# A change to a kernel

A Trainium2 kernel in raw Bass. Each change is traced through the code before it is run; then its result is given, and at the end why.

## The inputs

From the reference program:

~~~python
D_MODEL = 1024
BATCH = 1
SEQ = 512
DEPTH = 2
DEC_BATCH = 1
DEC_SEQ = 32
PAST_LEN = 1024
CHUNK = 64
N_EVEN = (DEPTH + 1) // 2
N_ODD = DEPTH // 2
EPS = 1e-6
A_CHUNK = 128
A_WIDTH = D_MODEL // 2
A_HEADS = 4
A_GROUP = A_WIDTH // A_HEADS
B_HEAD_DIM = 64
B_Q_HEADS = (D_MODEL // 2) // B_HEAD_DIM
B_KV_HEADS = 2
B_GROUPS = B_Q_HEADS // B_KV_HEADS
B_WINDOW = 128
B_WIN_CHUNKS = B_WINDOW // CHUNK
B_QW = B_Q_HEADS * B_HEAD_DIM
B_KW = B_KV_HEADS * B_HEAD_DIM
ROPE_DIMS = B_HEAD_DIM // 4
ROPE_THETA = 500000.0
AB_IN = 2 * A_WIDTH + B_QW + 2 * B_KW
AB_OUT = A_WIDTH + B_QW
C_WINDOWS = (2, 4, 8, 16)
C_GROUPS = len(C_WINDOWS)
C_GROUP = D_MODEL // C_GROUPS
C_HIST = max(C_WINDOWS) - 1
D_FF = -(-8 * D_MODEL // (3 * 256)) * 256
kernel_name = 'hybrid_streaming_encoder_step'
_drawn_inputs = setup_inputs
def setup_inputs(seed: int = 0) -> dict:
    key = jax.random.key(seed)
    ks = jax.random.split(key, 18)
    f32 = jnp.float32
    nrm = lambda k, shape, s: jax.random.normal(k, shape, f32) * s
    return {
        'x_prompt': nrm(ks[0], (BATCH, SEQ, D_MODEL), 1.0),
        'x_sample': nrm(ks[1], (DEC_BATCH, DEC_SEQ, D_MODEL), 1.0),
        'cache_b_k': nrm(ks[2], (N_EVEN, DEC_BATCH, B_WINDOW, B_KV_HEADS, B_HEAD_DIM), 1.0),
        'cache_b_v': nrm(ks[3], (N_EVEN, DEC_BATCH, B_WINDOW, B_KV_HEADS, B_HEAD_DIM), 1.0),
        'state_c_pool': nrm(ks[4], (N_ODD, DEC_BATCH, C_HIST, D_MODEL), 1.0),
        'norm_g': 1.0 + nrm(ks[5], (DEPTH, 4, D_MODEL), 0.05),
        'ab_w_in': nrm(ks[6], (N_EVEN, D_MODEL, AB_IN), D_MODEL ** -0.5),
        'a_ln_g': 1.0 + nrm(ks[7], (N_EVEN, A_WIDTH), 0.05),
        'a_ln_b': nrm(ks[8], (N_EVEN, A_WIDTH), 0.02),
        'a_ws': nrm(ks[9], (N_EVEN, A_HEADS, A_CHUNK, A_CHUNK), A_CHUNK ** -0.5),
        'a_bs': 1.0 + nrm(ks[10], (N_EVEN, A_HEADS, A_CHUNK), 0.05),
        'b_sinks': nrm(ks[11], (N_EVEN, B_Q_HEADS), 0.5),
        'ab_w_out': nrm(ks[12], (N_EVEN, AB_OUT, D_MODEL), AB_OUT ** -0.5),
        'c_w': nrm(ks[13], (N_ODD, C_GROUPS, C_GROUP, C_GROUP), C_GROUP ** -0.5),
        'c_scale': 1.0 + nrm(ks[14], (N_ODD, D_MODEL), 0.05),
        'ffn_w_in': nrm(ks[15], (DEPTH, D_MODEL, 2 * D_FF), D_MODEL ** -0.5),
        'ffn_w_out': nrm(ks[16], (DEPTH, D_FF, D_MODEL), D_FF ** -0.5),
    }
def setup_inputs(seed=0):
    import zlib
    import numpy as np
    out = dict(_drawn_inputs(seed))
    spreads = {}
    factors = {'a_ln_b': 2.956, 'b_sinks': 8.0}
    for name, (base, spread) in spreads.items():
        noise = np.random.default_rng([zlib.crc32(name.encode()), seed]).standard_normal(out[name].shape)
        drawn = base * np.exp(spread * noise) if base else spread * noise
        out[name] = __import__('jax').numpy.asarray(drawn.astype(out[name].dtype))
    for name, factor in factors.items():
        out[name] = (out[name] * factor).astype(out[name].dtype)
    return out
~~~

## The kernel

This version passes the check below. Parts that the changes do not touch are left out, as marked.

~~~python
from contextlib import ExitStack
import concourse.bass as bass
import numpy as np
from concourse import mybir
F32 = mybir.dt.float32
F32R = mybir.dt.float32r
ACT = mybir.ActivationFunctionType
ALU = mybir.AluOpType
AX = mybir.AxisListType
P = 128
D = 1024
KC = D // P
SEQ, DEC, PAST = 512, 32, 1024
TOK = SEQ + DEC
HALF = TOK // 2
DFF = 2816
FC = DFF // P
# ... lines 18 to 22 left out
NQ, NKV = 8, 2
ROPE, THETA = 16, 500000.0
# ... lines 25 to 29 left out
SCALE = HD ** -0.5
TILES = [(t * P, P) for t in range(SEQ // P)] + [(SEQ, DEC)]
NT = len(TILES)
STEP = P - HIST
POOL_TILES = [(t * STEP, min(P, TOK - t * STEP)) for t in range(-(-SEQ // STEP))]
POOL_OUT = [(t0 + (HIST if t0 else 0), t0 + n) for t0, n in POOL_TILES]
TAIL, TAIL_SEQ = POOL_TILES[-1][1], SEQ - POOL_TILES[-1][0]
# ... lines 37 to 39 left out
PIECES = ((0, 6), (6, 12), (12, 17), (17, 22))
MIXER_STORES = (5, 7)
U_STEPS = (3, 3, 2, 3, 3, 2, 3, 3, 2, 4, 4)
U_THROUGH = (2, 5, 8)
# ... lines 44 to 52 stand in the diff
U_IN = 0
U_OUT = U_IN + 14
U_FI = (U_OUT + KC, U_OUT + KC + 2 * FC + 4 * KC + 2)
U_FO = (U_FI[0] + 2 * FC, U_FI[1] + 2 * FC)
U_C = U_FO[0] + 4 * KC
U_END = U_FO[1] + 4 * KC
# ... lines 59 to 62 left out
    for base in U_FO:
# ... lines 64 to 84 left out
def pooling_matrices():
# ... lines 86 to 89 left out
    first, later, last = [], [], []
# ... lines 91 to 99 left out
def build(nc, x_prompt, x_sample, cache_k, cache_v, state, norm_g, ab_w_in, ln_g, ln_b, a_ws, a_bs, b_sinks,
          ab_w_out, c_w, c_scale, ffn_w_in, ffn_w_out, constants,
          y_p, y_s, bk_p, bv_p, cp_p, bk_s, bv_s, cp_s, av_s):
    with ExitStack() as ctx:
        def sb(name, shape, dt=F32, scope=ctx):
            return scope.enter_context(nc.sbuf_tensor(name, shape, dt))
        def sem(name):
            return ctx.enter_context(nc.semaphore(name))
        ps = ctx.enter_context(nc.psum_tensor("ps", [P, 8 * 512], F32))
        def flat(b, c0, n, p=P):
            return ps[0:p, b * 512 + c0:b * 512 + c0 + n]
        def pair(b):
            return ps[:, b * 512:(b + 2) * 512].rearrange("p (b n) -> p b n", b=2)[:, :, 0:HALF]
        def frames(b):
            return slice(b * HALF, (b + 1) * HALF)
        def quarter(k):
            return tmp[:, k % 2, frames(k // 2 % 2)]
        def halves(ap):
            return ap.rearrange("p (b n) -> p b n", b=2)
        h = sb("h", [P, KC, TOK])
        xhi = sb("xhi", [P, KC, TOK], F32R)
# ... lines 121 to 126 left out
        r_post = sb("r_post", [P, TOK])
        r_pre = sb("r_pre", [P, TOK])
        acc_post = sb("acc_post", [P, TOK])
        acc_pre = sb("acc_pre", [P, TOK])
        tmp = sb("tmp", [P, 2, TOK])
        tmp2 = sb("tmp2", [P, 2, TOK])
        ident = sb("ident", [P, P])
# ... lines 134 to 136 left out
        rstd = sb("rstd", [P, 6])
# ... lines 138 to 140 left out
        def gain(layer, j, k):
            c = (layer * 4 + j) * KC + k
            return gains[:, c:c + 1]
# ... lines 144 to 184 left out
        with ExitStack() as ffn:
            mhi = sb("mhi", [P, FC, TOK], F32R, ffn)
            mlo = sb("mlo", [P, FC, TOK], F32R, ffn)
        with ExitStack() as pool_scope:
            h_tok = sb("h_tok", [P, NT, D], F32, pool_scope)
            z_pool = sb("z_pool", [P, KC, TOK], F32, pool_scope)
            pool_out = sb("pool_out", [P, D], F32, pool_scope)
            gain_diag = sb("gain_diag", [P, KC, P], F32, pool_scope)
# ... lines 193 to 196 left out
        with ExitStack() as end:
            y_tok = sb("y_tok", [P, NT, D], F32, end)
        w_loaded = [sem(f"w_loaded{i}") for i in range(NRAW)]
        w_hi, w_lo, w_used = sem("w_hi"), sem("w_lo"), sem("w_used")
# ... lines 201 to 206 left out
        gains_turned, gains_ready = sem("gains_turned"), sem("gains_ready")
        x_turned, x_squared = sem("x_turned"), sem("x_squared")
        h_first_even, h_first_odd = sem("h_first_even"), sem("h_first_odd")
        ws_turned, wm_ready, kc_turned, kc_ready = sem("ws_turned"), sem("wm_ready"), sem("kc_turned"), sem("kc_ready")
# ... lines 211 to 217 stand in the diff
        ln_rstd_ready, va_normed, va_scaled, va_ready = sem("ln_rstd_ready"), sem("va_normed"), sem("va_scaled"), sem("va_ready")
        v_evacuated, rope_swapped, rope_sined, rope_cosined = sem("v_evacuated"), sem("rope_swapped"), sem("rope_sined"), sem("rope_cosined")
        rope_done, k_s_ready, k_turned, k_out_ready = sem("rope_done"), sem("k_s_ready"), sem("k_turned"), sem("k_out_ready")
        gate_done, gate_biased, sinks_ready = sem("gate_done"), sem("gate_biased"), sem("sinks_ready")
        scored, s_masked, topped, peaked = sem("scored"), sem("s_masked"), sem("topped"), sem("peaked")
        shifted, sink_shifted, exp_done, summed = sem("shifted"), sem("sink_shifted"), sem("exp_done"), sem("summed")
        den_ready, rden_ready, p_ready = sem("den_ready"), sem("rden_ready"), sem("p_ready")
        p_turned, p_t_ready, pv_done, att_hi, att_lo = sem("p_turned"), sem("p_t_ready"), sem("pv_done"), sem("att_hi"), sem("att_lo")
        u_evacuated, u_gelu, ya_ready, ya_hi, ya_lo = sem("u_evacuated"), sem("u_gelu"), sem("ya_ready"), sem("ya_hi"), sem("ya_lo")
        ya_last, v_copied, v_turned, v_ready, rope_scaled = sem("ya_last"), sem("v_copied"), sem("v_turned"), sem("v_ready"), sem("rope_scaled")
# ... lines 228 to 238 stand in the diff
        @block.sync
        def _(sp):
# ... lines 241 to 286 left out
            def load_ffn(layer):
                w_in = ffn_w_in[layer].rearrange("(k p) n -> p k n", p=P)
                w_out = ffn_w_out[layer].rearrange("(c p) n -> p c n", p=P)
                base = U_FI[layer]
# ... lines 291 to 297 left out
                base = U_FO[layer]
# ... lines 299 to 307 left out
            for j in range(2):
                m = U_C + j
                raw_free(m)
                sp.dma_start(tiles(m).rearrange("p (k n) -> p k n", k=4),
                             c_w[0, 2 * j:2 * j + 2].rearrange("g m n -> (g m) n").rearrange("(k p) n -> p k n", p=P))\
# ... lines 313 to 322 stand in the diff
        @block.tensor
        def _(pe):
            def product(out, wh, wl, xh, xl, first, last):
# ... lines 326 to 328 left out
            def one_half(bank, b, m, tile, hi, lo, k, first, last):
                s = m % NSPLIT
                wh, wl = whi[:, s, tile * P:(tile + 1) * P], wlo[:, s, tile * P:(tile + 1) * P]
                return product(flat(bank + b, 0, HALF), wh, wl, hi[:, k, frames(b)], lo[:, k, frames(b)], first, last)
            def both_halves(bank, m, tile, hi, lo, k, first, last):
                for b in range(2):
                    mm = one_half(bank, b, m, tile, hi, lo, k, first, last)
                return mm
            def sum_squares_half(n, b):
                for t, c in enumerate((0, P, HALF - P)):
                    c += b * HALF
                    mm = pe.matmul(flat(6, 3 * b + t, 1), acc_post[:, c:c + P], ones[:, :], start=True, stop=True)
                mm.then_inc(sum_ready, 1)
            def spread_half(n, b):
                pe.wait_ge(rstd_ready, n + 1)
                for t, w in enumerate((P, P, HALF - 2 * P)):
                    lhs, rhs = rstd[:, 3 * b + t:3 * b + t + 1].broadcast_to([P, P]), ident[:, P - w:P]
                    mm = pe.matmul(flat(6, P + t * P, w), lhs, rhs, start=True, stop=True)
# ... lines 347 to 353 stand in the diff
                pe.wait_ge(rstd_ready, n + 1)
                for t, (t0, w) in enumerate(TILES):
                    if n == 0:
                        lhs, rhs = rstd[0:w, t:t + 1].broadcast_to([w, P]), ident[0:w, 0:w]
                    else:
                        lhs, rhs = rstd[:, t:t + 1].broadcast_to([P, P]), ident[:, P - w:P]
                    mm = pe.matmul(flat(6, P + t0, w), lhs, rhs, start=True, stop=True)
                mm.then_inc(rstd_spread, 1)
# ... lines 362 to 560 left out
            def ffn_layer(layer, n_post):
                base = U_FI[layer]
# ... lines 563 to 585 left out
                with pe.Fori(1, FC // 2) as i:
                    for j in range(4):
                        pe.wait_ge(w_lo, i * 4 + (base + j + 1))
                        if j % 2 == 0:
                            pe.wait_ge(gu_scaled, i * 2 + (FC * layer + j // 2 - 1))
                        for k in range(KC):
                            mm = both_halves(2 * j, base + j, k, xhi, xlo, k, k == 0, k == KC - 1)
# ... lines 593 to 601 stand in the diff
                            pe.wait_ge(m_lo, FC * layer + b)
# ... lines 603 to 630 stand in the diff
                    pe.wait_ge(band_act, 1)
                if n >= 2:
                    pe.wait_ge(x_lo, X_POOL + n - 1)
                for t, (a, b) in enumerate(POOL_OUT):
# ... lines 635 to 663 left out
            for e in range(KC):
# ... lines 665 to 686 stand in the diff
                if step:
                    act.wait_ge(w_loaded[m % NRAW], i * (16 * step // NRAW) + loaded(m))
                    act.wait_ge(w_used, i * step + (m - NSPLIT + 1))
                else:
                    act.wait_ge(w_loaded[m % NRAW], loaded(m))
                    if m >= NSPLIT:
                        act.wait_ge(w_used, m - NSPLIT + 1)
                n = unit_columns(m)
                act.activation(whi[:, m % NSPLIT, 0:n], raw[:, m % NRAW, 0:n], ACT.Copy).then_inc(w_hi, 1)
            def root_half(n, b):
                act.wait_ge(sum_ready, n)
                c = slice(3 * b, 3 * b + 3)
                act.activation(rms[:, c], flat(6, 3 * b, 3), ACT.Sqrt, scale=1.0 / D, bias=eps[:, :]).then_inc(rms_ready, 1)
            def keep_spread_half(n, b):
                act.wait_ge(rstd_spread, spreads(n))
                act.activation(r_post[:, frames(b)], flat(6, P, HALF), ACT.Copy).then_inc(r_ready, 1)
            def root(n):
                if n == 0:
                    act.wait_ge(x_squared, NT)
                    src = ssq[:, :]
# ... lines 707 to 713 stand in the diff
                        .then_inc(rms_ready, 1)
                    return
                act.activation(rms[:, 0:NT], src, ACT.Sqrt, scale=1.0 / D, bias=eps[:, :]).then_inc(rms_ready, 1)
            def keep_spread(n, dst):
                act.wait_ge(rstd_spread, spreads(n))
                act.activation(dst[:, :], flat(6, P, TOK), ACT.Copy).then_inc(r_ready, 1)
            def warm(func):
                act.activation(warmed[:, :], eps[:, :], func)
# ... lines 722 to 821 left out
            def evacuate_z(e, out, squares, src, scale=1.0):
                act.activation(out, src, ACT.Copy, scale=scale)
                if e >= 2:
                    act.wait_ge(acc_added, e - 1)
                act.activation(squares, src, ACT.Square, scale=scale).then_inc(z_evacuated, 1)
            def evacuate_out(e):
                d, b = OUT_STEPS[e]
                bank = OUT_BANKS[e % 3]
                if b == 0:
                    act.wait_ge(out_half_done, e - 3)
                else:
                    act.wait_ge(w_used, U_OUT + d + 1)
                if b is None:
# ... lines 835 to 853 stand in the diff
                    hi_part(U_OUT + e)
# ... lines 855 to 862 left out
                keep_spread_half(1, 0)
                split = lambda k: gain(0, 2, k)
                residual_half(0, 0, split, {0: lambda: step(10), 2: lambda: evacuate_out(11), 4: lambda: root_half(2, 1)})
# ... lines 866 to 891 stand in the diff
                warm(ACT.Silu)
                act.wait_ge(out_stored, 16 * MIXER_STORES[layer])
                base = U_FI[layer]
                def tiles_pair(i, following, i2, step2):
                    for f in range(2):
# ... lines 897 to 900 left out
                        act.activation(mhi[:, bass.ds(i * 2 + f, 1), :].rearrange("p o n -> p (o n)"), tmp2[:, 1, :],
                                       ACT.Copy).then_inc(m_hi, 1)
                        hi_part(following + 2 * f + 1, i2, step2)
                with act.Fori(0, FC // 2 - 1) as i:
                    tiles_pair(i, base + 4, i, 4)
# ... lines 906 to 944 stand in the diff
            def pool_evacuate(e, b):
                if b and e % 4 == 3:
                    act.wait_ge(w_used, U_C + e // 4 + 1)
                else:
                    act.wait_ge(pool_done, KC + e - e // 4 + 1 if b else e + 1)
                if b:
                    act.wait_ge(acc_added, Z_BEFORE[2] + KC + e - 1)
                    act.activation(tmp2[:, e % 2, frames(1)], flat(POOL_BANKS[1][e % 4], 0, HALF), ACT.Square,
                                   scale=scale_c(e)).then_inc(z_squared, 1)
# ... lines 954 to 956 left out
            for j in range(len(POOLS) + 1):
                for o in range(2):
                    if j < len(POOLS):
                        n = 2 * j + o
                        act.wait_ge(pooled, n + 1)
                        act.activation(xhi[:, n, :], flat(2 * o, POOL_AT, TOK), ACT.Copy).then_inc(x_hi, 1)
# ... lines 963 to 989 stand in the diff
                dve.wait_ge(w_hi, i * step + (m + 1) if step else m + 1)
                s, n = m % NSPLIT, unit_columns(m)
                dve.tensor_tensor(wlo[:, s, 0:n], raw[:, m % NRAW, 0:n], whi[:, s, 0:n].bitcast(F32), ALU.subtract)\
# ... lines 993 to 1006 stand in the diff
            dve.memset(wm_t[CHUNK:P, :, 0:CHUNK], 0.0)
            dve.memset(v_s[DEC:CHUNK, :], 0.0).then_inc(set_gaps, 1)
# ... lines 1009 to 1044 left out
            half = ROPE // 2
# ... lines 1046 to 1107 left out
            def shift(c):
# ... lines 1109 to 1119 left out
                if c == NCH:
# ... lines 1121 to 1124 left out
                    srcs, scale = [dst[:, g:g + 1, :] for g in range(NKV)], 1.0
# ... lines 1126 to 1173 left out
            def add_squares(s, n, slot, i=0, step=0, b=None):
                n += Z_BEFORE[s]
                if step:
                    dve.wait_ge(z_evacuated, i * step + (n + 1))
                    dve.wait_ge(acc_added, i * step + n)
                else:
                    dve.wait_ge(z_evacuated, n + 1)
                    if n:
                        dve.wait_ge(acc_added, n)
                c = slice(0, TOK) if b is None else frames(b)
                dve.tensor_tensor(acc_post[:, c], acc_post[:, c], tmp2[:, slot, c], ALU.add).then_inc(acc_added, 1)
            def residual_half(s, b, layer, source, between):
                c = frames(b)
                def scale(k):
                    n = H_BEFORE[s] + KC * b + k
                    if n >= 4:
                        dve.wait_ge(h_added, n - 3)
                    dve.tensor_tensor(quarter(k), source[:, k, c], r_post[:, c], ALU.mult).then_inc(half_scaled_dve, 1)
                def lo(k):
                    dve.wait_ge(x_hi, X_FFN[layer] + KC * b + k + 1)
                    dve.scalar_tensor_tensor(xlo[:, k, c], h[:, k, c], gain(layer, 2, k), xhi[:, k, c].bitcast(F32),
                                             ALU.mult, ALU.subtract).then_inc(x_lo, 1)
                scale(0)
# ... lines 1197 to 1210 stand in the diff
                    lo_part(U_OUT + e)
                dve.wait_ge(acc_zeroed, 1)
# ... lines 1213 to 1219 left out
                dve.wait_ge(r_ready, spreads(1))
                residual_half(0, 0, 0, z, {0: lambda: step(10), 2: lambda: add_squares(0, 11, 1, b=1),
                                            4: lambda: invert_half(2, 1)})
# ... lines 1223 to 1240 stand in the diff
                dve.wait_ge(out_stored, 16 * MIXER_STORES[layer])
                base = U_FI[layer]
                fb = FC * layer
# ... lines 1244 to 1264 left out
                base = U_FO[layer]
                s = 2 * layer + 1
                dve.wait_ge(acc_zeroed, s + 1)
                with dve.Fori(0, KC // 2 - 1) as i:
                    for d in range(2):
# ... lines 1270 to 1286 stand in the diff
            dve.wait_ge(acc_zeroed, 3)
            for j in range(len(POOLS) + 1):
                for o in range(2):
                    if j < len(POOLS):
                        c = 2 * j + o
                        dve.wait_ge(x_hi, X_POOL + 2 * j + o + 1)
                        dve.tensor_tensor(xlo[:, c, :], flat(2 * o, POOL_AT, TOK), xhi[:, c, :].bitcast(F32), ALU.subtract)\
                            .then_inc(x_lo, 1)
# ... lines 1295 to 1317 stand in the diff
            pool.memset(ssq[:, :], 1.0)
            pool.memset(ones[:, :], 1.0).then_inc(set_up, 1)
            pool.memset(k_s[:, DEC:CHUNK], 0.0)
# ... lines 1321 to 1342 left out
            for c in range(NCH + 1):
# ... lines 1344 to 1347 left out
                pool.tensor_tensor(p, p, rden[:, b, 0:n].unsqueeze(2).broadcast_to([P, n, w]), ALU.mult).then_inc(p_ready, 1)
            for t in range(AH - 1):
                pool.wait_ge(u_gelu, t + 1)
# ... lines 1351 to 1365 stand in the diff
                        pool.wait_ge(h_added, n - 3)
# ... lines 1367 to 1383 stand in the diff
            pool.tensor_tensor(gain_diag[:, :, :], ident[:, :].unsqueeze(1).broadcast_to([P, KC, P]),
                               gains[:, c:c + KC].unsqueeze(2).broadcast_to([P, KC, P]), ALU.mult).then_inc(diag_ready, 1)
            pool.dma_start(h_tok[TAIL:TAIL + HIST, NT - 1, :], state[0, 0]).then_inc(hist_loaded, 16)
            c = P + 2 * TOK
            for dst in (band_first, band_later, band_last):
                n = 4 * dst.shape[2]
                pool.dma_start(dst[:, :, :].rearrange("p g n -> p (g n)"), constants[:, c:c + n]).then_inc(band_loaded, 16)
# ... lines 1391 to 1401 stand in the diff
            pool.dma_start(cp_p[0, 0], pool_out[TAIL_SEQ - HIST:TAIL_SEQ, :]).then_inc(out_stored, 16)
            pool.dma_start(cp_s[0, 0], pool_out[TAIL - HIST:TAIL, :]).then_inc(out_stored, 16)
            m = U_FI[1] + 2
            pool.wait_ge(w_hi, m + 1)
            pool.wait_ge(w_lo, m)
# ... lines 1407 to 1414 stand in the diff
         (1, 1, DEC, NKV, HD), (1, 1, DEC, NKV, HD), (1, 1, HIST, D), (1, 1, DEC, AH, P)]
# ... lines 1416 to 1431 left out
~~~

## The check

Each version is built for the chip and then run in the instruction-level simulator with its race detector on. The run must end, and the outputs must be finite and agree with the reference within bounds. A version can fail by a data race, a semaphore race, a deadlock, NaN or inf, wrong values, a read of memory that it has not written, or a refusal by the build. The simulator fills memory that was never written with NaN and refuses most reads of bytes that still belong to an earlier tile.

## Change 1, to the kernel above

~~~diff
--- before.py
+++ after.py
@@ -44,9 +44,9 @@
 GATE_BANKS = (0, 2, 4, 0)
 OUT_STEPS = [(d, None) for d in range(4)] + [(d, b) for b in range(2) for d in range(4, KC)]
 OUT_BANKS = (2, 4, 0)
-NORM_POST = (1, 4, 6, 9)
-Z_BEFORE = (0, len(OUT_STEPS), len(OUT_STEPS) + KC, len(OUT_STEPS) + 3 * KC)
-H_BEFORE = (0, 2 * KC, 3 * KC, 5 * KC)
+NORM_POST = (1, 4, 7, 10)
+Z_BEFORE = (0, len(OUT_STEPS), len(OUT_STEPS) + KC + 1, len(OUT_STEPS) + 3 * KC + 1)
+H_BEFORE = (0, 2 * KC, 4 * KC, 6 * KC)
 X_FFN, X_POOL = (KC, 4 * KC), 3 * KC
 POOL_BANKS = ((4, 5), (0, 1, 2, 3))
 SUM_AT, SPREAD_AT = (0, 0), (3, 3)
@@ -211,7 +211,7 @@
         sum_ready, rms_ready, rstd_ready = sem("sum_ready"), sem("rms_ready"), sem("rstd_ready")
         rstd_spread, r_ready = sem("rstd_spread"), sem("r_ready")
         z_evacuated, acc_zeroed, acc_added = sem("z_evacuated"), sem("acc_zeroed"), sem("acc_added")
-        z_scaled, half_scaled_dve, half_scaled_pool = sem("z_scaled"), sem("half_scaled_dve"), sem("half_scaled_pool")
+        half_scaled_dve, half_scaled_pool = sem("half_scaled_dve"), sem("half_scaled_pool")
         h_added, h_squared, pre_added = sem("h_added"), sem("h_squared"), sem("pre_added")
         x_hi, x_lo = sem("x_hi"), sem("x_lo")
         va_gelu, va_stats, va_bn, ln_rms_ready = sem("va_gelu"), sem("va_stats"), sem("va_bn"), sem("ln_rms_ready")
@@ -228,11 +228,12 @@
         gu_scaled, silu_done, m_ready, m_hi, m_lo = sem("gu_scaled"), sem("silu_done"), sem("m_ready"), sem("m_hi"), sem("m_lo")
         diag_ready, h_turned, h_tok_ready = sem("diag_ready"), sem("h_turned"), sem("h_tok_ready")
         band_dve, band_act, pooled, pool_out_ready = sem("band_dve"), sem("band_act"), sem("pooled"), sem("pool_out_ready")
-        pool_done, out_half_done, z_squared = sem("pool_done"), sem("out_half_done"), sem("z_squared")
+        pool_done, out_half_done, ffn_half_done = sem("pool_done"), sem("out_half_done"), sem("ffn_half_done")
+        z_squared = sem("z_squared")
         y_turned, y_ready_act, y_ready_dve = sem("y_turned"), sem("y_ready_act"), sem("y_ready_dve")
         y_stored, out_stored = sem("y_stored"), sem("out_stored")
         def spreads(n):
-            return n + 1 if n < 5 else n
+            return n + 1 if n < 6 else n
         def h_first_wait(engine, k):
             engine.wait_ge(h_first_odd if k % 2 else h_first_even, k // 2 + 1)
         block = ctx.enter_context(nc.Block())
@@ -313,10 +314,9 @@
                     .then_inc(w_loaded[m % NRAW], 16)
             load_ffn(1)
             for t, (t0, n) in enumerate(TILES):
-                if t % 2 == 0:
-                    sp.wait_ge(y_ready_act, t // 2 + 1)
-                else:
-                    sp.wait_ge(y_ready_dve, t // 2 + 1)
+                sp.wait_ge(y_ready_act, min(t, 2) + 1 if t < NT - 1 else NT - 1)
+                if t == 3:
+                    sp.wait_ge(y_ready_dve, 1)
                 dst = y_p[0, t0:t0 + n, :] if t0 < SEQ else y_s[0]
                 sp.dma_start(dst, y_tok[0:n, t, :]).then_inc(y_stored, 16)
             sp.wait_ge(y_stored, 16 * NT)
@@ -347,7 +347,7 @@
                 mm.then_inc(rstd_spread, 1)
             def sum_squares(n, acc):
                 for t in range(NT):
-                    c, w = POOL_TILES[t] if n == 5 else (t * P if t < NT - 1 else TOK - P, P)
+                    c, w = POOL_TILES[t] if n == 6 else (t * P if t < NT - 1 else TOK - P, P)
                     mm = pe.matmul(flat(6, t, 1, w), acc[:, c:c + w], ones[:, :], start=True, stop=True)
                 mm.then_inc(sum_ready, 1)
             def spread(n):
@@ -593,9 +593,10 @@
                         mm.then_inc(w_used, 1)
                 pe.wait_ge(gu_scaled, FC * (layer + 1))
                 base = U_FO[layer]
-                with pe.Fori(0, KC // 2) as i:
+                z_before = Z_BEFORE[2 * layer + 1]
+                with pe.Fori(0, KC // 2 - 1) as i:
                     for d in range(2):
-                        pe.wait_ge(z_evacuated, i * 2 + (Z_BEFORE[2 * layer + 1] + d - 1))
+                        pe.wait_ge(z_evacuated, i * 2 + (z_before + d - 1))
                         for j, (a, b) in enumerate(PIECES):
                             m = base + 4 * d + j
                             pe.wait_ge(w_lo, i * 8 + (m + 1))
@@ -603,28 +604,57 @@
                             for c in range(a, b):
                                 mm = both_halves(2 * d, m, c - a, mhi, mlo, c, c == 0, c == FC - 1)
                             mm.then_inc(w_used, 1)
-                pe.wait_ge(acc_added, Z_BEFORE[2 * layer + 1] + KC)
-                sum_squares(n_post + 2, acc_post)
-                spread(n_post + 2)
+                pe.wait_ge(z_evacuated, z_before + KC - 3)
+                for j, (a, b) in enumerate(PIECES):
+                    m = base + 4 * (KC - 2) + j
+                    pe.wait_ge(w_lo, m + 1)
+                    for c in range(a, b):
+                        mm = both_halves(0, m, c - a, mhi, mlo, c, c == 0, c == FC - 1)
+                    mm.then_inc(w_used, 1)
+                pe.wait_ge(z_evacuated, z_before + KC - 2)
+                for half in range(2):
+                    for j, (a, b) in enumerate(PIECES):
+                        m = base + 4 * (KC - 1) + j
+                        if half == 0:
+                            pe.wait_ge(w_lo, m + 1)
+                        for c in range(a, b):
+                            mm = one_half(2, half, m, c - a, mhi, mlo, c, c == 0, c == FC - 1)
+                        if half == 1:
+                            mm.then_inc(w_used, 1)
+                        elif j == 3:
+                            mm.then_inc(ffn_half_done, 1)
+                        if half == 1 and j == 0:
+                            pe.wait_ge(acc_added, z_before + KC)
+                            sum_squares_half(n_post + 2, 0)
+                        if half == 1 and j == 2:
+                            spread_half(n_post + 2, 0)
+                pe.wait_ge(acc_added, z_before + KC + 1)
+                pe.wait_ge(r_ready, spreads(n_post + 2))
+                sum_squares_half(n_post + 3, 1)
             ffn_layer(0, 2)
-            for k in range(KC):
-                pe.wait_ge(h_added, H_BEFORE[1] + k + 1)
-                if k == 0:
-                    pe.wait_ge(diag_ready, 1)
-                if k >= 3:
-                    pe.wait_ge(h_tok_ready, k - 2)
-                for t, (c, w) in enumerate(POOL_TILES):
-                    mm = pe.matmul(flat(2 * (k % 3), t * P, P, w), h[:, k, c:c + w], gain_diag[:, k, :],
-                                   start=True, stop=True)
-                mm.then_inc(h_turned, 1)
+            for b in range(2):
+                for k in range(KC):
+                    n = KC * b + k
+                    pe.wait_ge(h_added, H_BEFORE[1] + n + 1)
+                    if n == 0:
+                        pe.wait_ge(diag_ready, 1)
+                    if k >= 3:
+                        pe.wait_ge(h_tok_ready, n - 2)
+                    for t in ((0, 1), (2, 3, 4))[b]:
+                        c, w = POOL_TILES[t]
+                        mm = pe.matmul(flat(2 * (k % 3) + b, (t - 2 * b) * P, P, w), h[:, k, c:c + w], gain_diag[:, k, :],
+                                       start=True, stop=True)
+                    mm.then_inc(h_turned, 1)
+                    if b == 0 and k == 3:
+                        spread_half(5, 1)
             pe.wait_ge(pre_added, H_BEFORE[2])
-            sum_squares(5, acc_pre)
+            sum_squares(6, acc_pre)
             def pool_chunk(n):
                 g = n // 2
                 bank = 2 * (n % 2)
                 cols = slice(n * P, (n + 1) * P)
                 if n == 0:
-                    pe.wait_ge(h_tok_ready, KC)
+                    pe.wait_ge(h_tok_ready, 2 * KC)
                     pe.wait_ge(hist_loaded, 16)
                     pe.wait_ge(band_loaded, 64)
                     pe.wait_ge(band_dve, 1)
@@ -665,22 +695,25 @@
                 pool_product(e, 1)
                 if e == 2:
                     pe.wait_ge(acc_added, Z_BEFORE[2] + KC)
-                    sum_squares_half(6, 0)
+                    sum_squares_half(7, 0)
                 if e == 5:
-                    spread_half(6, 0)
-            ffn_layer(1, 7)
-            for k in range(KC):
-                pe.wait_ge(h_added, H_BEFORE[3] + k + 1)
-                if k == 0:
-                    pe.wait_ge(r_ready, spreads(9))
-                for t in range(NT - 1):
-                    mm = pe.transpose(flat(2 * t, k * P, P), h[:, k, t * P:(t + 1) * P], ident[:, :])
-                    if k == KC - 1:
+                    spread_half(7, 0)
+            ffn_layer(1, 8)
+            for b in range(2):
+                for k in range(KC):
+                    n = KC * b + k
+                    pe.wait_ge(h_added, H_BEFORE[3] + n + 1)
+                    if b == 1 and k == 0:
+                        pe.wait_ge(y_ready_act, 1)
+                    for t in ((0, 1), (2, 3, 4))[b]:
+                        t0, w = TILES[t]
+                        mm = pe.transpose(flat(2 * (t % 4), k * P, P, w), h[:, k, t0:t0 + w], ident[:, :])
+                        if b == 1 and k == KC - 1:
+                            mm.then_inc(y_turned, 1)
+                    if k == 3 or (b == 0 and k == KC - 1):
                         mm.then_inc(y_turned, 1)
-            pe.wait_ge(y_ready_act, 1)
-            for k in range(KC):
-                mm = pe.transpose(flat(0, k * P, P, DEC), h[:, k, SEQ:TOK], ident[:, :])
-            mm.then_inc(y_turned, 1)
+                    if b == 0 and k == 3:
+                        spread_half(11, 1)
         @block.scalar
         def _(act):
             def hi_part(m, i=0, step=0):
@@ -707,7 +740,7 @@
                 else:
                     act.wait_ge(sum_ready, n)
                     src = flat(6, 0, NT)
-                if n == 5:
+                if n == 6:
                     act.activation(rms[0:TAIL, NT - 1:NT], flat(6, NT - 1, 1, TAIL), ACT.Sqrt, scale=1.0 / D,
                                    bias=eps[0:TAIL, :])
                     act.activation(rms[:, 0:NT - 1], flat(6, 0, NT - 1), ACT.Sqrt, scale=1.0 / D, bias=eps[:, :])\
@@ -835,19 +868,24 @@
                     evacuate_z(e, halves(z[:, d, :]), halves(tmp2[:, e % 2, :]), pair(bank))
                 else:
                     evacuate_z(e, z[:, d, frames(b)], tmp2[:, e % 2, frames(b)], flat(bank + b, 0, HALF))
-            def residual_half(s, b, split, between):
+            def residual_half(s, b, split, between, follow=None):
                 for k in range(KC):
                     n = H_BEFORE[s] + KC * b + k
                     act.wait_ge(h_added, n + 1)
-                    act.activation(xhi[:, k, frames(b)], h[:, k, frames(b)], ACT.Copy, scale=split(k)).then_inc(x_hi, 1)
+                    if split:
+                        act.activation(xhi[:, k, frames(b)], h[:, k, frames(b)], ACT.Copy, scale=split(k)).then_inc(x_hi, 1)
                     if k == 0:
                         act.activation(acc_pre[:, frames(b)], h[:, k, frames(b)], ACT.Square).then_inc(h_squared, 1)
                     else:
                         if k >= 3:
                             act.wait_ge(pre_added, n - 1)
                         act.activation(tmp2[:, k % 2, frames(b)], h[:, k, frames(b)], ACT.Square).then_inc(h_squared, 1)
+                    if follow and k:
+                        follow(b, k - 1)
                     if k in between:
                         between[k]()
+                if follow:
+                    follow(b, KC - 1)
             def after_mixer_ab():
                 def step(e):
                     evacuate_out(e)
@@ -866,26 +904,6 @@
                 keep_spread_half(2, 1)
                 residual_half(0, 1, split, {5: lambda: hi_part(U_FI[0] + 3)})
             after_mixer_ab()
-            def residual(s, split, late, follow=None):
-                warm(ACT.Sqrt)
-                root(NORM_POST[s])
-                keep_spread(NORM_POST[s], r_post)
-                for k in range(KC):
-                    act.wait_ge(h_added, H_BEFORE[s] + k + 1)
-                    if split is not None:
-                        act.activation(xhi[:, k, :], h[:, k, :], ACT.Copy, scale=split(k)).then_inc(x_hi, 1)
-                    if k == 0:
-                        act.activation(acc_pre[:, :], h[:, k, :], ACT.Square).then_inc(h_squared, 1)
-                    else:
-                        if k >= 3:
-                            act.wait_ge(pre_added, H_BEFORE[s] + k - 1)
-                        act.activation(tmp2[:, k % 2, :], h[:, k, :], ACT.Square).then_inc(h_squared, 1)
-                    if follow and k:
-                        follow(k - 1)
-                    if k == 4 and late is not None:
-                        hi_part(late)
-                if follow:
-                    follow(KC - 1)
             def ffn_layer(layer, n_post):
                 root(n_post + 1)
                 keep_spread(n_post + 1, r_pre)
@@ -906,39 +924,47 @@
                 tiles_pair(FC // 2 - 1, U_FO[layer], 0, 0)
                 base = U_FO[layer]
                 s = 2 * layer + 1
-                def chunks_pair(i, last):
-                    for d in range(2):
-                        for j in range(4):
-                            m = base + 4 * d + j + 4
-                            if not last:
-                                hi_part(m, i, 8)
-                            elif 8 * (KC // 2 - 1) + m < U_END and not (d == 1 and j == 3):
-                                hi_part(8 * (KC // 2 - 1) + m)
-                        if last:
-                            n = KC - 2 + d
-                            act.wait_ge(w_used, base + 4 * n + 4)
-                            evacuate_z(Z_BEFORE[s] + n, halves(z[:, n, :]), halves(tmp2[:, d, :]), pair(2 * d))
-                        else:
-                            evacuate_z_loop(s, d, i, 2 * d, base + 4 * d + 4)
                 def evacuate_z_loop(s, d, i, bank, used):
                     act.wait_ge(w_used, i * 8 + used)
                     act.activation(halves(z[:, bass.ds(i * 2 + d, 1), :].rearrange("p o n -> p (o n)")), pair(bank), ACT.Copy)
                     act.wait_ge(acc_added, i * 2 + (Z_BEFORE[s] + d - 1))
                     act.activation(halves(tmp2[:, d, :]), pair(bank), ACT.Square).then_inc(z_evacuated, 1)
                 with act.Fori(0, KC // 2 - 1) as i:
-                    chunks_pair(i, False)
-                chunks_pair(KC // 2 - 1, True)
+                    for d in range(2):
+                        for j in range(4):
+                            hi_part(base + 4 * d + j + 4, i, 8)
+                        evacuate_z_loop(s, d, i, 2 * d, base + 4 * d + 4)
+                for j in range(4):
+                    hi_part(base + 4 * (KC - 1) + j)
+                act.wait_ge(w_used, base + 4 * (KC - 1))
+                evacuate_z(Z_BEFORE[s] + KC - 2, halves(z[:, KC - 2, :]), halves(tmp2[:, 0, :]), pair(0))
+            def evacuate_last(s, b):
+                if b == 0:
+                    act.wait_ge(ffn_half_done, s // 2 + 1)
+                else:
+                    act.wait_ge(w_used, U_FO[s // 2] + 4 * KC)
+                evacuate_z(Z_BEFORE[s] + KC - 1 + b, z[:, KC - 1, frames(b)], tmp2[:, 1, frames(b)], flat(2 + b, 0, HALF))
             ffn_layer(0, 2)
-            def keep_turned_h(k):
-                act.wait_ge(h_turned, k + 1)
+            def keep_turned_h(b, k):
+                act.wait_ge(h_turned, KC * b + k + 1)
                 c = slice(k * P, (k + 1) * P)
-                act.activation(h_tok[0:TAIL, NT - 1, c], flat(2 * (k % 3) + 1, 0, P, TAIL), ACT.Copy)
-                act.activation(h_tok[:, 0:NT - 1, c], flat(2 * (k % 3), 0, 512).rearrange("p (t n) -> p t n", n=P),
+                bank = 2 * (k % 3) + b
+                if b:
+                    act.activation(h_tok[0:TAIL, NT - 1, c], flat(bank, 2 * P, P, TAIL), ACT.Copy)
+                act.activation(h_tok[:, 2 * b:2 * b + 2, c], flat(bank, 0, 2 * P).rearrange("p (t n) -> p t n", n=P),
                                ACT.Copy).then_inc(h_tok_ready, 1)
-            residual(1, None, U_FI[1] + 1, keep_turned_h)
-            root(5)
+            evacuate_last(1, 0)
+            warm(ACT.Sqrt)
+            hi_part(U_C)
+            root_half(4, 0)
+            hi_part(U_C + 1)
+            keep_spread_half(4, 0)
+            residual_half(1, 0, None, {0: lambda: evacuate_last(1, 1), 3: lambda: root_half(5, 1)}, keep_turned_h)
+            keep_spread_half(5, 1)
+            residual_half(1, 1, None, {}, keep_turned_h)
+            root(6)
             act.wait_ge(band_loaded, 64)
-            act.wait_ge(rstd_ready, 6)
+            act.wait_ge(rstd_ready, 7)
             for t in (2, 3):
                 op = act.activation(band_r[t][:, :, :], band_later[:, :, :], ACT.Copy, scale=rstd[:, t:t + 1])
             op.then_inc(band_act, 1)
@@ -963,27 +989,46 @@
                 for o in range(2):
                     if j:
                         pool_evacuate(2 * (j - 1) + o, 0)
+                if j in (1, 2):
+                    hi_part(U_FI[1] + j - 1)
             for e in range(KC):
                 pool_evacuate(e, 1)
                 if e == 3:
-                    root_half(6, 0)
+                    root_half(7, 0)
                 if e == 4:
                     hi_part(U_FI[1] + 2)
                 if e == 6:
-                    keep_spread_half(6, 0)
+                    keep_spread_half(7, 0)
             split_1 = lambda k: gain(1, 2, k)
-            residual_half(2, 0, split_1, {4: lambda: root_half(7, 1)})
-            keep_spread_half(7, 1)
+            residual_half(2, 0, split_1, {4: lambda: root_half(8, 1)})
+            keep_spread_half(8, 1)
             residual_half(2, 1, split_1, {5: lambda: hi_part(U_FI[1] + 3)})
-            ffn_layer(1, 7)
+            ffn_layer(1, 8)
+            evacuate_last(3, 0)
             warm(ACT.Sqrt)
-            root(9)
-            keep_spread(9, r_post)
-            for t, (t0, n) in enumerate(TILES):
-                if t % 2 == 0:
-                    act.wait_ge(y_turned, t + 1)
-                    act.activation(y_tok[0:n, t, :], flat(0 if t == NT - 1 else 2 * t, 0, D, n), ACT.Copy)\
-                        .then_inc(y_ready_act, 1)
+            root_half(10, 0)
+            keep_spread_half(10, 0)
+            evacuate_last(3, 1)
+            root_half(11, 1)
+            def keep_y(t, upper):
+                n = TILES[t][1]
+                op = act.activation(y_tok[0:n, t, 512 * upper:512 * (upper + 1)], flat(2 * (t % 4) + upper, 0, 512, n), ACT.Copy)
+                if upper:
+                    op.then_inc(y_ready_act, 1)
+            act.wait_ge(y_turned, 1)
+            keep_y(0, 0)
+            keep_y(1, 0)
+            keep_spread_half(11, 1)
+            act.wait_ge(y_turned, 2)
+            keep_y(0, 1)
+            keep_y(1, 1)
+            act.wait_ge(y_turned, 3)
+            for t in (2, 3, 4):
+                keep_y(t, 0)
+            act.wait_ge(y_turned, 4)
+            keep_y(2, 1)
+            act.wait_ge(y_turned, 6)
+            keep_y(4, 1)
         @block.vector
         def _(dve):
             def lo_part(m, i=0, step=0):
@@ -993,14 +1038,14 @@
                     .then_inc(w_lo, 1)
             def invert(n):
                 dve.wait_ge(rms_ready, n + 1)
-                if n == 5:
+                if n == 6:
                     dve.reciprocal(rstd[0:TAIL, NT - 1:NT], rms[0:TAIL, NT - 1:NT])
                     dve.reciprocal(rstd[:, 0:NT - 1], rms[:, 0:NT - 1]).then_inc(rstd_ready, 1)
                     return
                 dve.reciprocal(rstd[:, 0:NT], rms[:, 0:NT]).then_inc(rstd_ready, 1)
             def invert_half(n, b):
                 dve.wait_ge(rms_ready, n + 1)
-                if n == 6:
+                if n == 7:
                     dve.wait_ge(pool_out_ready, 1)
                 c = slice(3 * b, 3 * b + 3)
                 dve.reciprocal(rstd[:, c], rms[:, c]).then_inc(rstd_ready, 1)
@@ -1197,14 +1242,15 @@
                 for k in range(KC):
                     if k % 2 and k < KC - 1:
                         scale(k + 1)
-                    dve.wait_ge(half_scaled_pool if k % 2 else half_scaled_dve, KC // 2 * (2 * layer + b) + k // 2 + 1)
-                    dve.scalar_tensor_tensor(h[:, k, c], quarter(k), gain(layer, 1, k), h[:, k, c],
+                    dve.wait_ge(half_scaled_pool if k % 2 else half_scaled_dve, KC // 2 * (2 * s + b) + k // 2 + 1)
+                    dve.scalar_tensor_tensor(h[:, k, c], quarter(k), gain(layer, 3 if s % 2 else 1, k), h[:, k, c],
                                              ALU.mult, ALU.add).then_inc(h_added, 1)
-                    if k:
+                    if k and s % 2 == 0:
                         lo(k - 1)
                     if k in between:
                         between[k]()
-                lo(KC - 1)
+                if s % 2 == 0:
+                    lo(KC - 1)
             def after_mixer_ab():
                 def step(e):
                     add_squares(0, e, e % 2, b=1)
@@ -1223,18 +1269,6 @@
                 dve.wait_ge(r_ready, spreads(2))
                 residual_half(0, 1, 0, z, {5: lambda: lo_part(U_FI[0] + 3)})
             after_mixer_ab()
-            def residual(s, layer, late):
-                invert(NORM_POST[s])
-                dve.wait_ge(r_ready, spreads(NORM_POST[s]))
-                for k in range(KC):
-                    n = H_BEFORE[s] + k
-                    dve.wait_ge(h_added, n - 1)
-                    dve.tensor_tensor(tmp[:, k % 2, :], z[:, k, :], r_post[:, :], ALU.mult).then_inc(z_scaled, 1)
-                    dve.wait_ge(z_scaled, KC * (s // 2) + k + 1)
-                    dve.scalar_tensor_tensor(h[:, k, :], tmp[:, k % 2, :], gain(layer, 3, k), h[:, k, :],
-                                             ALU.mult, ALU.add).then_inc(h_added, 1)
-                    if k == 5 and late is not None:
-                        lo_part(late)
             def ffn_layer(layer, n_post):
                 invert(n_post + 1)
                 dve.wait_ge(r_ready, spreads(n_post + 1))
@@ -1270,17 +1304,21 @@
                         for j in range(4):
                             lo_part(base + 4 * d + j + 4, i, 8)
                         add_squares(s, d, d, i, 2)
-                for d in range(2):
-                    for j in range(4):
-                        m = base + 8 * (KC // 2 - 1) + 4 * d + j + 4
-                        if m < U_END and not (d == 1 and j == 3):
-                            lo_part(m)
-                    add_squares(s, KC - 2 + d, d)
+                for j in range(4):
+                    lo_part(base + 4 * (KC - 1) + j)
+                add_squares(s, KC - 2, 0)
+                add_squares(s, KC - 1, 1, b=0)
             ffn_layer(0, 2)
-            residual(1, 0, U_FI[1] + 1)
-            invert(5)
+            lo_part(U_C)
+            invert_half(4, 0)
+            lo_part(U_C + 1)
+            dve.wait_ge(r_ready, spreads(4))
+            residual_half(1, 0, 0, z, {0: lambda: add_squares(1, KC, 1, b=1), 3: lambda: invert_half(5, 1)})
+            dve.wait_ge(r_ready, spreads(5))
+            residual_half(1, 1, 0, z, {})
+            invert(6)
             dve.wait_ge(band_loaded, 64)
-            dve.wait_ge(rstd_ready, 6)
+            dve.wait_ge(rstd_ready, 7)
             dve.tensor_scalar(band_r[0][:, :, :], band_first[:, :, :], rstd[:, 0:1], None, ALU.mult)
             dve.tensor_scalar(band_r[NT - 1][0:TAIL, :, :], band_last[0:TAIL, :, :], rstd[0:TAIL, NT - 1:NT], None, ALU.mult)
             dve.tensor_scalar(band_r[1][:, :, :], band_later[:, :, :], rstd[:, 1:2], None, ALU.mult).then_inc(band_dve, 1)
@@ -1295,23 +1333,28 @@
                 for o in range(2):
                     if j:
                         add_squares(2, 2 * (j - 1) + o, o, b=0)
+                if j in (1, 2):
+                    lo_part(U_FI[1] + j - 1)
             for e in range(KC):
                 dve.wait_ge(z_squared, e + 1)
                 dve.tensor_scalar(z_pool[:, e, frames(1)], flat(POOL_BANKS[1][e % 4], 0, HALF), scale_c(e), None, ALU.mult)\
                     .then_inc(z_evacuated, 1)
                 add_squares(2, KC + e, e % 2, b=1)
                 if e == 3:
-                    invert_half(6, 0)
-            dve.wait_ge(r_ready, spreads(6))
-            residual_half(2, 0, 1, z_pool, {4: lambda: invert_half(7, 1)})
+                    invert_half(7, 0)
             dve.wait_ge(r_ready, spreads(7))
+            residual_half(2, 0, 1, z_pool, {4: lambda: invert_half(8, 1)})
+            dve.wait_ge(r_ready, spreads(8))
             dve.wait_ge(w_lo, U_FI[1] + 3)
             residual_half(2, 1, 1, z_pool, {5: lambda: lo_part(U_FI[1] + 3)})
-            ffn_layer(1, 7)
-            residual(3, 1, None)
-            for t in (1, 3):
-                dve.wait_ge(y_turned, t + 1)
-                dve.tensor_copy(y_tok[:, t, :], flat(2 * t, 0, D)).then_inc(y_ready_dve, 1)
+            ffn_layer(1, 8)
+            invert_half(10, 0)
+            dve.wait_ge(r_ready, spreads(10))
+            residual_half(3, 0, 1, z, {0: lambda: add_squares(3, KC, 1, b=1), 3: lambda: invert_half(11, 1)})
+            dve.wait_ge(r_ready, spreads(11))
+            residual_half(3, 1, 1, z, {})
+            dve.wait_ge(y_turned, 5)
+            dve.tensor_copy(y_tok[:, 3, 512:D], flat(7, 0, 512)).then_inc(y_ready_dve, 1)
         @block.gpsimd
         def _(pool):
             pool.memset(eps[:, :], EPS)
@@ -1351,15 +1394,15 @@
                 pool.wait_ge(gate_biased, t + 1)
                 pool.tensor_tensor(gated[:, t, :], gated[:, t, :], u_raw[:, t, :], ALU.mult).then_inc(ya_ready, 1)
             def add_square(s, b, k):
-                n = H_BEFORE[s] + KC * (b or 0) + k
-                c = slice(0, TOK) if b is None else frames(b)
+                n = H_BEFORE[s] + KC * b + k
                 pool.wait_ge(h_squared, n + 1)
                 if k == 0:
                     pool.sem_inc(pre_added, 1)
                     return
                 pool.wait_ge(pre_added, n)
-                pool.tensor_tensor(acc_pre[:, c], acc_pre[:, c], tmp2[:, k % 2, c], ALU.add).then_inc(pre_added, 1)
-            def residual_halves(s, source, n_post):
+                pool.tensor_tensor(acc_pre[:, frames(b)], acc_pre[:, frames(b)], tmp2[:, k % 2, frames(b)], ALU.add)\
+                    .then_inc(pre_added, 1)
+            def residual_halves(s, source):
                 def scale(b, k):
                     n = H_BEFORE[s] + KC * b + k
                     if n >= 4:
@@ -1367,17 +1410,18 @@
                     pool.tensor_tensor(quarter(k), source[:, k, frames(b)], r_post[:, frames(b)], ALU.mult)\
                         .then_inc(half_scaled_pool, 1)
                 for b in range(2):
-                    pool.wait_ge(r_ready, spreads(n_post + b))
+                    pool.wait_ge(r_ready, spreads(NORM_POST[s] + b))
                     scale(b, 1)
                     scale(b, 3)
                     for k in range(KC):
-                        add_square(s, b, k)
+                        if s < 3:
+                            add_square(s, b, k)
                         if k in (1, 3):
                             scale(b, k + 4)
             def zero_sum(n):
                 pool.wait_ge(sum_ready, n)
                 pool.memset(acc_post[:, :], 0.0).then_inc(acc_zeroed, 1)
-            residual_halves(0, z, 1)
+            residual_halves(0, z)
             zero_sum(2)
             pool.wait_ge(w_used, U_FO[0] + 4 * KC)
             c = (4 + 0) * KC
@@ -1391,11 +1435,10 @@
                 c += n
             pool.dma_start(band_r[NT - 1][TAIL:TAIL + HIST, :, :].rearrange("p g n -> p (g n)"),
                            constants[TAIL:TAIL + HIST, c - n:c]).then_inc(band_loaded, 16)
-            zero_sum(4)
-            for k in range(KC):
-                add_square(1, None, k)
-            pool.wait_ge(h_tok_ready, KC)
-            pool.wait_ge(rstd_ready, 6)
+            residual_halves(1, z)
+            zero_sum(5)
+            pool.wait_ge(h_tok_ready, 2 * KC)
+            pool.wait_ge(rstd_ready, 7)
             pool.tensor_scalar(pool_out[0:TAIL, :], h_tok[0:TAIL, NT - 1, :], rstd[0:TAIL, NT - 1:NT], None, ALU.mult)\
                 .then_inc(pool_out_ready, 1)
             pool.wait_ge(pool_out_ready, 1)
@@ -1407,8 +1450,9 @@
             pool.tensor_tensor(wlo[:, m % NSPLIT, :], raw[:, m % NRAW, :], whi[:, m % NSPLIT, :].bitcast(F32), ALU.subtract)\
                 .then_inc(w_lo, 1)
             pool.wait_ge(out_stored, 16 * MIXER_STORES[1])
-            residual_halves(2, z_pool, 6)
-            zero_sum(7)
+            residual_halves(2, z_pool)
+            zero_sum(8)
+            residual_halves(3, z)
 _INS = ["x_prompt", "x_sample", "cache_b_k", "cache_b_v", "state_c_pool", "norm_g", "ab_w_in", "a_ln_g", "a_ln_b",
         "a_ws", "a_bs", "b_sinks", "ab_w_out", "c_w", "c_scale", "ffn_w_in", "ffn_w_out"]
 _OUTS = [(1, SEQ, D), (1, DEC, D), (1, 1, WIN, NKV, HD), (1, 1, WIN, NKV, HD), (1, 1, HIST, D),
~~~

### Trace

1. Hunks in order.
- Constants: `NORM_POST` (1,4,7,10), `Z_BEFORE` (0,12,21,37), `H_BEFORE` (0,16,32,48).
- Semaphores: `z_scaled` goes, `ffn_half_done` comes, `spreads` pivots at 6.
- SP: new waits before the five y stores.
- PE: sum for n==6; FFN-out loop cut to 3 trips, chunk 6 whole in banks 0/1, chunk 7 by halves in banks 2 and 3; two half norms; h turning by halves in banks 0-5; y transposes by halves.
- ACT: `follow` in `residual_half`, `evacuate_last`, `keep_turned_h(b, k)`, moved weight splits, `keep_y`.
- DVE: `residual_half` serves all four s; `lo_part` moved; one y copy.
- Pool: `residual_halves` for s=0..3, `zero_sum(5)` and `zero_sum(8)`.

2. Norm numbering. The norms now are 0; 1,2; 3; 4,5; 6; 7,8; 9; 10,11. Norm 0 uses `x_squared`, so `sum_ready` n belongs to norm n, while `rms_ready` and `rstd_ready` reach n+1. Norm 6 alone has no spread, so `r_ready` is 5 and 6 after norms 4 and 5, then 7 after norm 7: `return n + 1 if n < 6 else n` matches. For zeroing, `zero_sum(2)`, `(5)`, `(8)` each follow both half sums of a post norm. With the earlier first zeroing, `acc_zeroed` is 2, 3, 4 where DVE waits for `s + 1` = 2, then 3, then 4.

3. Event counts. s=1 now has 9 z events (7 whole, 2 halves), so 12+9=21; the pooling adds 16, giving 37. The residuals give 16 `h_added` each. `half_scaled` thresholds `KC // 2 * (2 * s + b)` fit four per half for every s. `X_POOL` = 24 still holds because odd s passes `split` None and skips `lo`.

4. Does chunk 7 keep all its weights over two halves? Half 0 waits `w_lo` for all four units before any `w_used` of chunk 7. NSPLIT's definition is left out. The `Fori` loops index `m % NSPLIT` with steps 4 and 8, and `OUT_STEPS` already holds units d=4..7 across two halves, `w_used` being waited for in the second; that needs four slots. With four, `hi_part(base+28+j)` needs `w_used` base+25+j, all from chunk 6. `hi_part(U_C)` needs base+29, which half 1, j=0 gives before PE blocks.

5. Can half 1 deadlock? At j=0 PE waits `acc_added` z_before+8. ACT's `evacuate_last(1, 0)` needs only `ffn_half_done` 1, and DVE's `add_squares(s, KC - 1, 1, b=0)` follows. At j=2 `spread_half(4, 0)` waits `rstd_ready` 5: ACT does `hi_part(U_C)`, `root_half(4, 0)`; DVE does `lo_part(U_C)`, `invert_half(4, 0)`. Neither needs anything from PE later than j=0's sums. `hi_part(U_C + 1)` needs base+30, which j=1 gives. Pool sits at `w_used, U_FO[0] + 4 * KC`, met by j=3 without Pool's help. No cycle forms.

6. PSUM in the FFN tail. Chunk 6 into bank 0 waits z_before+5, so chunk 4 is out; chunk 7 into bank 2 waits z_before+6, so chunk 5 is out. While ACT reads bank 2 in `evacuate_last(1, 0)`, PE writes bank 3 and bank 6. The skill page on PSUM makes the bank the unit that must be kept apart, and these differ. Bank 6 is rewritten by `sum_squares_half(n_post + 3, 1)` only after `pe.wait_ge(r_ready, spreads(n_post + 2))`, so ACT's spread read is over.

7. Second half of chunk 7. PE waits `acc_added` z_before+9. DVE reaches it at k=0 through `add_squares(1, KC, 1, b=1)`; ACT evacuates at k=0, after `h_added` 17, with `follow` not yet called. For `tmp2[:, 1, frames(1)]`, chunk 5's add is event 5, and `evacuate_z` waits `acc_added` z_before+7: covered. ACT's later square at b=1, k=1 follows `keep_spread_half(5, 1)`, which depends on sum 5 and hence on that add.

8. h turning. Pool tiles start at 0, 113, 226, 339, 452 with widths 128 four times and 92. Tiles 0 and 1 end at 241, inside the first 272 columns; tile 2 crosses and belongs to b=1. Banks are `2 * (k % 3) + b`: k=3, b=0 waits `h_tok_ready` 1; b=1, k=3 (n=11) waits 9, the read of bank 1; n=15 waits 13. b=1's first three use banks 1, 3, 5, whose FFN contents are drained by `acc_added` z_before+9 and `gu_scaled`. The tail read at `2 * P` matches `(t - 2 * b) * P` for t=4.

9. Does `spread_half(5, 1)` after k=3 block? It needs `rstd_ready` 6. ACT at k=3 first does `follow(0, 2)` (`h_turned` 3, given), then `root_half(5, 1)`; DVE inverts at its k=3, needing Pool's scale 3, which comes before Pool's adds. PE's k=3 itself needs `h_tok_ready` 1 from ACT's k=1. The chain ends.

10. Aliased storage. `h_tok`, `gain_diag` and the pooling bytes overlie `mhi`/`mlo`. `gain_diag` waits the last `w_used`, which half 1 now raises after all reads of `mhi` and `mlo`. ACT's copies into `h_tok` come after `h_turned`, on PE behind those matmuls, and Pool's DMA of `state` into it comes behind the same `w_used` wait as `gain_diag`; TensorE matmuls complete in program order by the skill page on TensorE. `y_tok` is closed likewise by `y_turned`.

11. Moved splits. `U_FI[1]` and +1 are split at j=1 and j=2 on both ACT and DVE, needing `w_used` U_C-1 and U_C, already reached. Pool's +2 waits `w_lo` U_FI[1]+2, and DVE's +3 waits U_FI[1]+3, so the `w_lo` increments stay ordered.

12. Output. `y_turned`: 1 at b=0 k=3, 2 at b=0 k=7, 3 at b=1 k=3, then 4, 5, 6 for t=2, 3, 4. `keep_y(0, 0)` and `(1, 0)` read banks 0 and 2 while PE writes 1 and 3. Tile 4 reuses banks 0/1 after `y_ready_act` 1, raised by `keep_y(0, 1)`, the last reader of tile 0. Tile 3 uses bank 6, and `h_added` 57 implies that ACT's `keep_spread_half(11, 1)` finished. At 3, ACT reads banks 4, 6, 0 while PE writes 5, 7, 1. At 4 it reads bank 5; at 5 DVE reads bank 7 while PE writes bank 1.

13. Stores. `y_ready_act` goes 1, 2, 3, 4 for tiles 0, 1, 2, 4. SP waits 1, 2, 3, 3, 4. Tile 3's lower half, `keep_y(3, 0)`, precedes `keep_y(2, 1)` on ACT, a strict FIFO by the skill page on PSUM; its upper half waits `y_ready_dve` 1.

14. Pool in s=3: without `add_square`, scales run 1, 3, 5, 7, each gated by `h_added` n-3; `quarter` slots stay four deep. In s=1, `pre_added` reaches 32 as `sum_squares(6, acc_pre)` awaits.

15. Weighing. No fault was found on printed lines. The riskiest new access is bank 6 reused by tile 3's transposes, closed by `pe.wait_ge(h_added, H_BEFORE[3] + n + 1)`. Residual doubt lies with left-out lines, mainly NSPLIT. The forecast is a pass.

Verdict before the run: it passes the check (chance of passing: 85 in 100).

### Result

The version passed the check.

## Why change 1 passed

A near version failed with a data race:

~~~text
RaceCondition: Single-core race (core 0)
READ(rstd) without proper synchronization with prior op WRITE(rstd) which is DVE instruction #457, but this READ is only synchronized with DVE instructions through #455.
Prior Instruction I-5848 : DVE Reciprocal out=[dt.float32@rstd_set:[[6, 128], [1, 4]]] in=[dt.float32@rms_set:[[6, 128], [1, 4]]]  update:S[rstd_ready]++1
[cut]
~~~

From that version to this one:

~~~diff
--- before.py
+++ after.py
@@ -1319,5 +1319,5 @@
             invert(6)
             dve.wait_ge(band_loaded, 64)
-            dve.wait_ge(rstd_ready, 6)
+            dve.wait_ge(rstd_ready, 7)
             dve.tensor_scalar(band_r[0][:, :, :], band_first[:, :, :], rstd[:, 0:1], None, ALU.mult)
             dve.tensor_scalar(band_r[NT - 1][0:TAIL, :, :], band_last[0:TAIL, :, :], rstd[0:TAIL, NT - 1:NT], None, ALU.mult)
~~~

The change adds one norm ahead of the pooling norm, which moves from number 5 to 6. A reciprocal for norm n raises `rstd_ready` to n + 1, so the old wait of 6 is now met by `invert_half(5, 1)`, one norm too early. Every reader of norm 6's `rstd` had to move too.

On DVE the line that does so is `dve.wait_ge(rstd_ready, 7)`, printed between `invert(6)` and the `band_r` products. ACT and Pool carry the same 7.

The near version differs only in that DVE line, with 6. The message names the earlier writer: a Reciprocal of 128 partitions by 4 columns that increments `rstd_ready`. That is `dve.reciprocal(rstd[:, 0:NT - 1], ...)` in the `n == 6` branch, with NT = 5. The reader's text is cut; it is likely `dve.tensor_scalar(band_r[0][:, :, :], ..., rstd[:, 0:1], ...)`, the next data instruction.

The deciding rule is the message's: program order on DVE does not order that read. The skill page on VectorE agrees, reporting a `[P,1]` statistic read stale as the next op's scalar operand. In the kernel before the change 6 was right, because the pooling norm was `invert(5)`. The near version on a chip: not run.

The trace in hindsight. No step's conclusion proved false, but three details did. Step 3 said that odd s passes `split` None; on ACT that holds for s=1 alone, since no `residual_half` is called there for s=3. Step 5 said that `evacuate_last(1, 0)` needs only `ffn_half_done` 1; its `evacuate_z` also waits `acc_added` z_before+6, which chunk 5's add gives earlier. Step 6 had PE write bank 6 while ACT reads bank 2; those sums wait for `acc_added` z_before+8, which comes after that read. Step 2 came closest to the cause: `rstd_ready` reaches n + 1, hence 7 for norm 6. No step then tested the three `wait_ge(rstd_ready, 7)` lines against that number, so the place where the near version broke was passed over. Step 15 instead named bank 6 as the riskiest access; the near version's fault was elsewhere. Step 4 rested on NSPLIT, which is left out, and inferred four slots; the pass removes that doubt for the simulator. Step 13 took ACT's FIFO to order `keep_y(3, 0)` before the store of tile 3; the page states a FIFO queue, and a simulator pass does not settle completion order on the chip.

To carry over. When a change inserts a norm and renumbers the rest, recompute each literal wait on the shared counter for every engine that reads the result, including the engine that wrote it.
